# A change to a kernel

A Trainium2 kernel in Tile. Each change is traced through the code before it is run; then its result is given, and at the end why.

## The inputs

From the reference program:

~~~python
D_MODEL = 1024
BATCH = 1
SEQ = 1024
DEPTH = 2
CTX_LEN = 256
GRID_W = 64
D_MIX = D_MODEL
D_SSD = D_MIX // 2
SSD_HEAD_DIM = 64
SSD_HEADS = D_SSD // SSD_HEAD_DIM
SSD_GROUPS = 2
SSD_HPG = SSD_HEADS // SSD_GROUPS
SSD_STATE = 128
SSD_CONV = 3
SSD_CHUNK = 128
D_S5 = D_MIX - D_SSD
S5_CH = 16
S5_GROUPS = D_S5 // S5_CH
S5_STATE = 64
FFN_CONV = 3
D_FF = 2816
XBC_DIM = D_SSD + 2 * SSD_GROUPS * SSD_STATE
D_PROJ = D_SSD + XBC_DIM + 2 * SSD_HEADS + D_S5
NORM_EPS = 1e-6
kernel_name = 'hybrid_bidir_ssd_s5_flow_block'
~~~

The reference program's inputs, by name, type and shape:

~~~text
x: float32 [1, 1024, 1024]
c: float32 [1, 1024]
ctx: float32 [1, 256, 1024]
c_ctx: float32 [1024]
w_ada: float32 [2, 1024, 6144]
b_ada: float32 [2, 6144]
g_pre_mix: float32 [2, 1024]
g_post_mix: float32 [2, 1024]
g_pre_ffn: float32 [2, 1024]
g_post_ffn: float32 [2, 1024]
w_in: float32 [2, 1024, 2064]
ssd_conv_w: float32 [2, 3, 1024]
ssd_conv_b: float32 [2, 1024]
ssd_dt_bias: float32 [2, 2, 8]
ssd_a_log: float32 [2, 2, 8]
ssd_d: float32 [2, 8]
ssd_norm_g: float32 [2, 512]
s5_a_re: float32 [2, 2, 32, 64]
s5_a_im: float32 [2, 2, 32, 64]
s5_log_dt: float32 [2, 2, 32]
s5_b_re: float32 [2, 32, 64, 16]
s5_b_im: float32 [2, 32, 64, 16]
s5_c_re: float32 [2, 32, 16, 64]
s5_c_im: float32 [2, 32, 16, 64]
s5_d: float32 [2, 512]
s5_glu_w: float32 [2, 512, 512]
s5_glu_b: float32 [2, 512]
w_out: float32 [2, 1024, 1024]
ffn_w_up: float32 [2, 1024, 5632]
ffn_conv_w: float32 [2, 3, 5632]
ffn_conv_b: float32 [2, 5632]
ffn_w_down: float32 [2, 2816, 1024]
~~~

## The kernel

This version passes the check below. Parts that the changes do not touch are left out, as marked.

~~~python
import math
from contextlib import ExitStack
import concourse.bass as bass
import concourse.tile as tile
from concourse import mybir
from concourse._compat import with_exitstack
F32 = mybir.dt.float32
F32R = mybir.dt.float32r
I32 = mybir.dt.int32
AF = mybir.ActivationFunctionType
OP = mybir.AluOpType
AX = mybir.AxisListType
P = 128
D = 1024
KT = D // P
SEQ = 1024
CTX = 256
TOK = SEQ + CTX
DEPTH = 2
NCH = TOK // P
NG = 32
GP = 16
NS = 64
CH = 16
T8 = 8
GAP = 2
CA = TOK // 8 + GAP
EPS = 1e-6
MAGIC = 12582912.0
HB = 640
# ... lines 31 to 37 left out
        self.kern, self.eng, self.last = kern, eng, None
# ... lines 39 to 47 left out
class Kern:
# ... lines 49 to 51 left out
        self.pe, self.sp = Queue(self, tc.nc.tensor), Queue(self, tc.nc.sync)
        self.bg, self.fg, self.late, self.flags, self.fgn, self.ytb = [], [], [], set(), 1, 2
    def pools(self):
        tc, ctx = self.tc, self.ctx
        self.const = ctx.enter_context(tc.tile_pool(name="const", bufs=1))
        self.par = ctx.enter_context(tc.tile_pool(name="par", bufs=2))
# ... lines 58 to 62 left out
        self.dram = ctx.enter_context(tc.tile_pool(name="dram", bufs=1, space=bass.MemoryType.DRAM))
    def pool(self, name, bufs=1, **kw):
        return self.tc.tile_pool(name=name, bufs=bufs, reuse_waits="tile", **kw)
    def tick(self, n=1):
        for _ in range(n):
            late, self.late = self.late, []
            for k, f in late:
                if k:
                    self.late.append((k - 1, f))
                else:
                    f()
            for _ in range(self.fgn):
                while self.fg and next(self.fg[0], StopIteration) is StopIteration:
                    self.fg.pop(0)
            while self.bg:
                it = self.bg.pop(0)
                if next(it, StopIteration) is not StopIteration:
                    self.bg.append(it)
                    break
    def defer(self, k, f):
        self.late.append((k, f))
    def flush(self):
        while self.late:
            k, f = self.late.pop(0)
            f()
# ... lines 88 to 98 left out
        return self.pss.tile([P, 512], F32, name=name, tag="ps")
# ... lines 100 to 184 left out
    def s5_tables(self, l, pool, pa):
# ... lines 186 to 191 left out
        dcol = pool.tile([P, 4], F32, name="dcol")
# ... lines 193 to 273 left out
        T = dict(lam=lam, wt=self.dram.tile([P, GP, 2, 2, P], F32, name=f"wt{l}"),
                 ct=self.dram.tile([P, NG, 3 * P], F32, name=f"ct{l}"))
        self.T[l] = T
        return pw, cN, bb, dcol
    def s5_powers(self, par, j, n, rev, dg, G):
# ... lines 279 to 281 left out
        return a.rearrange("p k g -> p g k").unsqueeze(3).to_broadcast([P, G, n, CH])
    def s5_tabw(self, l, T, par, pool, engs):
        nc = self.nc
        pw, cN, bb, dcol = par
        G = 2
        def put(w, gs, d):
# ... lines 288 to 292 left out
            ws = pool.tile([P, G, 2 * P], F32, name="ws")
            nc.scalar.copy(ws.rearrange("p g n -> p (g n)"), ps)
            self.defer(1, lambda: self.sp.dma_start(T["wt"][:, gs, d].rearrange("p g j n -> p g (j n)"), ws))
        for e in range(GP // G):
            for d in range(2):
# ... lines 298 to 301 left out
                bq = lambda j: bb[:, j, d, gs].unsqueeze(2).to_broadcast([P, G, 8, CH])
                self.cmul(engs[d], w[0], w[1], self.s5_powers(par, 0, 8, d == 0, dg, G),
                          self.s5_powers(par, 1, 8, d == 0, dg, G), bq(0), bq(1), m[0], m[1])
                self.defer(0, lambda w=w, gs=gs, d=d: put(w, gs, d))
                yield
    def s5_tabc(self, l, T, par, pool, engs):
        nc, v = self.nc, self.nc.vector
        pw, cN, bb, dcol = par
        ct = T["ct"]
        kk = self.dram.tile([NG, CH, 15 * CH], F32, name=f"kk{l}")
        G = 2
# ... lines 313 to 330 left out
        def fold(pk, kks, q, d):
            pkv = pk[:, :P].rearrange("p (k c) -> p k c", c=CH)
            if d == 0:
                v.tensor_copy(kks[:, 7:15], pkv)
                v.scalar_tensor_tensor(kks[:, 7], self.eye16, dcol[:, q:q + 1], kks[:, 7], op0=OP.mult, op1=OP.add)
            else:
                v.tensor_copy(kks[:, 0:7], pkv[:, 0:7])
                v.tensor_tensor(kks[:, 7], pkv[:, 7], kks[:, 7], op=OP.add)
                self.defer(1, lambda: self.sp.dma_start(dap(kk, q * P * 240, [[240, P], [1, 240]]),
                                                        kks.rearrange("p k c -> p (k c)")))
        for q in range(4):
            kks = pool.tile([P, 15, CH], F32, name="kks")
            for d in range(2):
# ... lines 344 to 348 left out
                for e in range(2):
# ... lines 350 to 354 left out
                    cq = lambda j: cN[:, j, gs].unsqueeze(2).to_broadcast([P, G, 9, CH])
# ... lines 356 to 358 left out
                    self.defer(0, lambda cc=cc, pk=pk, d=d, g0=g0, e=e: put(cc, pk, d, g0, e))
                    if e == 1:
                        self.defer(0, lambda pk=pk, kks=kks, q=q, d=d: fold(pk, kks, q, d))
                    yield
        for _ in range(4):
            yield
        for s in range(T8):
            self.sp.dma_start(ct[s * CH:(s + 1) * CH, :, 2 * P:],
                              dap(kk, (7 - s) * CH, [[240, CH], [240 * CH, NG], [1, P]]))
    def s5_load(self, m, ud, ut, pool):
        U = pool.tile([P, 8, CA], F32, name="U8", bufs=2)
        for t in range(T8):
            self.sp.dma_start(U[t * CH:(t + 1) * CH],
                                   dap(ud, (m * P * T8 + t) * CA, [[T8 * CA, CH], [CH * T8 * CA, 8], [1, CA]]))
        self.defer(3, lambda: self.sp.dma_start(ut[:, 8 * m:8 * m + 8], U))
        return U
    def s5_inputs(self, T, m, U, X, pool):
        nc = self.nc
        for g in range(4 * m, 4 * m + 4):
            W = pool.tile([P, 2, 2, P], F32, name="tabW", bufs=2)
            self.sp.dma_start(W, T["wt"][:, g])
            for d in range(2):
                ps = self.psum()
                pv = ps[:, :2 * CA].rearrange("p (j c) -> p j c", j=2)
                for j in range(2):
                    for h in range(2):
                        self.pe.matmul(pv[h * NS:(h + 1) * NS, j], W[:, d, j, h * NS:(h + 1) * NS],
                                         U[:, 2 * (g % 4) + h], start=True, stop=True, tile_position=(0, h * NS))
                nc.scalar.copy(X[:, :, d * GP + g, 1 - d:1 - d + CA], pv)
        for d in range(2):
            self.s5_pairs(T, X, d, m, False)
    def s5_pairs(self, T, X, d, m, post, pool=None):
        v = self.nc.vector
        cs, n = CA + 1, CA // 2
# ... lines 393 to 397 left out
        lam = T["lam"][:, 0, :, d * GP + 4 * m:d * GP + 4 * m + 4].unsqueeze(3)
        lm = [lam[:, 0:1].to_broadcast([P, 2, 4, n]), lam[:, 1:3].to_broadcast([P, 2, 4, n])]
        t = pool.tile([P, 2, 4, n], F32, name="sp") if post else \
            self.wp.tile([P, 2, 4, n], F32, name="sp", tag="adaw", bufs=1)
# ... lines 402 to 404 left out
    def s5_scan(self, T, X, pool):
        v = self.nc.vector
        cs = CA + 1
# ... lines 408 to 410 left out
        lam = T["lam"][:, 1].rearrange("p r (d g) -> p r d g", d=2)
        lm = lam[:, 0:1].to_broadcast([P, 2, 2, GP]), lam[:, 1:3]
        nc_ = CTX // T8
        for s in range(CA // 2 - GAP // 2):
            if s == 0:
                continue
            if s < nc_ // 2:
                cf, cb = 2 * s + 2, nc_ - 2 - 2 * s
            else:
                cf = 2 * s + GAP + 2
                cb = CA - 2 - (2 * s - nc_)
            if s == nc_ // 2:
                v.tensor_copy(X[:, :, 0:GP, nc_ + GAP], X[:, :, 0:GP, nc_])
                v.tensor_copy(X[:, :, GP:, CA], X[:, :, GP:, 0])
            cur = col(cf, cb)
            t1 = pool.tile([P, 2, 2, GP], F32, name="sc1", bufs=2)
            t2 = pool.tile([P, 2, 2, GP], F32, name="sc2", bufs=2)
            v.tensor_tensor(t1, col(cf - 2, cb + 2), lm[0], op=OP.mult)
            v.tensor_tensor(t2, col(cf - 2, cb + 2, True), lm[1], op=OP.mult)
            v.tensor_tensor(cur, cur, t1, op=OP.add)
            v.tensor_tensor(cur, cur, t2, op=OP.add)
            yield
    def s5_save(self, X, xh, d):
        tail = self.sp.tail
        for h in range(2):
            for j in range(2):
                i = self.sp.dma_start(xh[:, h, j * NS:(j + 1) * NS, d].rearrange("g n c -> n g c"),
                                      X[h * NS:(h + 1) * NS, j, d * GP:(d + 1) * GP, d:d + CA])
                self.order(i, tail)
    def s5_out(self, T, ut, xh, yd, pool, c0=0):
        nc = self.nc
        n = CA - c0
# ... lines 443 to 456 stand in the diff
            if q < 0:
                yield
                continue
            C_, K_, U_, H_ = L.pop(q)
            if q % 4 == 0:
                Y = pool.tile([P, 8, CA], F32, name="Y8")
            r = 2 * (q % 2)
            ps = self.psum()
            pv = ps[:, :2 * CA].rearrange("p (j c) -> p j c", j=2)
            for h in range(2):
                self.pe.matmul(pv[:, h, c0:], K_[:, r + h], U_[:, r + h, c0:], start=True, stop=False)
                for d in range(2):
                    self.pe.matmul(pv[:, h, c0:], C_[:, h, d], H_[:, h, d, c0:], start=False, stop=d == 1)
            r = 2 * (q % 4)
            nc.scalar.copy(Y[:, r:r + 2, c0:], pv[:, :, c0:])
            if q % 4 == 3:
                for t in range(T8):
                    self.sp.dma_start(dap(yd, ((q // 4) * P * T8 + t) * CA + c0,
                                          [[T8 * CA, CH], [CH * T8 * CA, 8], [1, n]]),
                                      Y[t * CH:(t + 1) * CH, :, c0:])
            yield
    def params(self, l, q):
        nc, I, par = self.nc, self.I, self.par
        v = nc.vector
        pr = self.prs[l] = {}
# ... lines 482 to 485 left out
        off = {}
        for nm, n in segs:
            q.dma_start(rows[r:r + n], dap(I[nm], l * n * P, [[P, n], [1, P]]))
            off[nm] = r
            r += n
        yield
        ps = self.psum()
# ... lines 493 to 495 left out
        for nm, n in segs:
            pr[nm] = cols[:, off[nm]:off[nm] + n]
# ... lines 498 to 518 left out
        pr["dt_bias"], pr["dcol"] = small[:, 0:16], small[:, 32:36]
# ... lines 520 to 525 left out
    def cond(self):
# ... lines 527 to 530 left out
        ps = self.psum()
        self.pe.transpose(ps[:, :16], rows, self.ident[:16, :16])
        self.cv = self.const.tile([P, KT, 62], F32, name="cv")
        v.memset(self.cv, 0.0)
        nc.scalar.activation(self.cv[:, :, 30:32].rearrange("p k r -> p r k"),
                             ps[:, :16].rearrange("p (r k) -> p r k", r=2), AF.Silu)
    def ada(self, l, pr, blocks, tags, ahead, gap=0):
# ... lines 538 to 543 left out
        raws, ps = {}, None
        for n in range(len(todo) + ahead):
# ... lines 546 to 551 left out
            if n >= ahead:
                i, k2 = todo[n - ahead]
                raw = raws.pop(n - ahead)
                if ps is None:
# ... lines 556 to 561 left out
            for _ in range(1 + gap):
# ... lines 563 to 566 left out
        ps = self.psum()
# ... lines 568 to 571 left out
        v.tensor_tensor(pr["ada"][:, c0:c0 + 4 * nb].rearrange("p (i j) r -> p i j r", j=4),
                        ps[:, :4 * m].rearrange("p (j i r) -> p i j r", j=4, r=2),
                        pr["b_ada"][:, c0:c0 + 4 * nb].rearrange("p (i j) -> p i j", j=4).unsqueeze(3)
                        .to_broadcast([P, nb, 4, 2]), op=OP.add)
    def modvec(self, pr, which):
        v, par = self.nc.vector, self.par
        a = pr["ada"]
        def g(nm):
            return pr[nm].unsqueeze(2).to_broadcast([P, 8, 2])
# ... lines 581 to 589 left out
        pr[which] = t
    def split(self, src, nk, n=P, eng=None):
        nc = self.nc
        raw = self.wp.tile([P, KT * P], F32, name="raw")
        hi = self.wp.tile([P, KT * P], F32R, name="whi")
        lo = self.wp.tile([P, KT * P], F32R, name="wlo")
        m = nk * n
        self.sp.last = nc.sync.dma_start(raw[:, :m].rearrange("p (k n) -> p k n", n=n), src)
# ... lines 598 to 601 left out
    def mm3(self, ps, w, a, sl, first=True, last=True):
        mm = self.nc.tensor.matmul
        whi, wlo = w
        for k, (ahi, alo) in enumerate(a):
            mm(ps, whi[:, k], ahi[:, sl], start=first and k == 0, stop=False)
            mm(ps, whi[:, k], alo[:, sl], start=False, stop=False)
            i = mm(ps, wlo[:, k], ahi[:, sl], start=False, stop=last and k == len(a) - 1)
        self.pe.last = i
    def unit(self, n, dt=F32, name="un"):
        return self.act.tile([P, UN], dt, name=name, tag="act")[:, :n]
    def stats(self, xs, n, pool, bufs=3):
# ... lines 613 to 615 left out
        nc.scalar.activation(acc, xs[0], AF.Square)
        for x in xs[1:]:
# ... lines 618 to 622 left out
        ps = self.psum()
# ... lines 624 to 626 left out
        self.rstd(rs[:, :nt], ps[:, :nt], nt, len(xs) * P)
        R = acc
        yield
        for j0 in range(0, nt, 4):
            m = min(4, nt - j0)
            ps = self.psum()
            for j in range(m):
                self.pe.matmul(ps[:, j * P:(j + 1) * P], rs[:, j0 + j:j0 + j + 1].to_broadcast([P, P]), self.ident,
                                 start=True, stop=True)
            nc.scalar.copy(R[:, j0 * P:(j0 + m) * P], ps[:, :m * P])
        return R
    def segs(self, t0, n):
        c = max(0, min(CTX - t0, n))
        return [(slice(a, b), r) for a, b, r in ((0, c, 1), (c, n, 0)) if a < b]
    def prenorm(self, xs, blk, R, A, B, out, pool):
        nc, v = self.nc, self.nc.vector
        t0, n, _ = blk
        for k in range(KT):
            t = pool.tile([P, n], F32, name="pn_t", tag="nt")
            v.tensor_tensor(t, xs[k], R, op=OP.mult)
            for sl, r in self.segs(t0, n):
                nc.scalar.activation(t[:, sl], t[:, sl], AF.Identity, bias=B[:, k, r:r + 1], scale=A[:, k, r:r + 1])
            out.append(self.split_act(t, n))
            yield
    def split_act(self, t, n):
        hi, lo = self.unit(n, F32R, "ahi"), self.unit(n, F32R, "alo")
# ... lines 653 to 655 left out
    def postnorm(self, xs, blk, G, pool, save):
        nc, v = self.nc, self.nc.vector
        t0, n, _ = blk
        R = yield from self.stats(xs, n, pool)
        for k in range(KT):
            xk = pool.tile([P, n], F32, name="xk", tag="nt")
            self.sp.dma_start(xk, self.xd[:, k, t0:t0 + n])
            v.tensor_tensor(xs[k], xs[k], R, op=OP.mult)
            for sl, r in self.segs(t0, n):
                v.scalar_tensor_tensor(xs[k][:, sl], xs[k][:, sl], G[:, k, r:r + 1], xk[:, sl], op0=OP.mult, op1=OP.add)
            if save:
                self.sp.dma_start(self.xd[:, k, t0:t0 + n], xs[k])
            yield
    def load_block(self, blk, pool):
        nc = self.nc
        t0, n, _ = blk
        xt = pool.tile([P, KT, HB], F32, name="xt", tag="big", bufs=2)
        for j in range(n // P):
            t = self.wp.tile([P, D], F32, name="tok", tag="raw" if j % 2 else "whi")
            tok = t0 + j * P
            src = dap(self.I["ctx"], tok * D, [[D, P], [1, D]]) if tok < CTX else \
                dap(self.I["x"], (tok - CTX) * D, [[D, P], [1, D]])
            self.sp.dma_start(t, src)
            for h in range(2):
# ... lines 680 to 682 left out
                nc.scalar.copy(xt[:, 4 * h:4 * h + 4, j * P:(j + 1) * P], ps.rearrange("p (k t) -> p k t", k=4))
        return [xt[:, k] for k in range(KT)]
    def save_block(self, xs, blk):
        t0, n, _ = blk
        for k in range(KT):
            self.sp.dma_start(self.xd[:, k, t0:t0 + n], xs[k])
    def store_out(self, xs, blk, pool):
        nc = self.nc
        t0, n, _ = blk
        for j in range(n // P):
            for h in range(2):
                ps = self.psum()
                for k in range(4):
                    self.pe.transpose(ps[:, k * P:(k + 1) * P], xs[4 * h + k][:, j * P:(j + 1) * P], self.ident)
                ob = pool.tile([P, 512], F32, name="ob", tag="nt")
                nc.scalar.copy(ob, ps)
                self.sp.dma_start(dap(self.out, (t0 - CTX + j * P) * D + h * 512, [[D, P], [1, 512]]), ob)
            yield
    def win(self, l, c0, n=P):
        return dap(self.I["w_in"], l * D * 2064 + c0, [[2064, P], [P * 2064, KT], [1, n]])
    def proj(self, w, H, parts):
        for b, o, n in parts:
            ps = self.psm.tile([P, 512], F32, name="mm")[:, :n]
            self.mm3(ps, w, H[b], slice(o, o + n))
            yield b, BLK0[b][0] + o, n, ps
            self.tick()
    def proj_u(self, l, H, m, parts, ud, pool, eng):
        nc = self.nc
        w = self.split(self.win(l, 1552 + m * P), KT, eng=eng)
        for b, (c0, nc_) in enumerate(((0, HB // T8 + GAP), (HB // T8 + GAP, HB // T8))):
            ub = pool.tile([P, T8, 82], F32, name="ub", tag="cv", bufs=2)[:, :, :nc_]
            if b == 0:
                nc.gpsimd.memset(ub[:, :, CTX // T8:CTX // T8 + GAP], 0.0)
            for _, t0, n, ps in self.proj(w, H, [x for x in parts if x[0] == b]):
                c = t0 // T8 + (GAP if t0 >= CTX else 0) - c0
                nc.scalar.copy(ub[:, :, c:c + n // T8], ps.rearrange("p (c t) -> p t c", t=T8))
            self.defer(0, lambda b=ub, c0=c0, n=nc_: self.sp.dma_start(ud[m * P:(m + 1) * P, :, c0:c0 + n], b))
    def proj_dt(self, l, H, parts, dtT):
        nc, g = self.nc, self.nc.gpsimd
        raw = self.wp.tile([P, KT, 16], F32, name="rawdt", tag="raw")
        self.sp.dma_start(raw, self.win(l, 1536, 16))
        dhi = self.wp.tile([P, KT, P], F32R, name="dhi", tag="whi")
        dlo = self.wp.tile([P, KT, P], F32R, name="dlo", tag="wlo")
        g.memset(dhi.bitcast(F32), 0.0)
        g.memset(dlo.bitcast(F32), 0.0)
        for d in range(2):
            s = slice(32 * d, 32 * d + 8)
            nc.scalar.copy(dhi[:, :, s], raw[:, :, 8 * d:8 * d + 8])
            g.tensor_tensor(dlo[:, :, s], raw[:, :, 8 * d:8 * d + 8], dhi[:, :, s].bitcast(F32), op=OP.subtract)
# ... lines 732 to 743 stand in the diff
        m = -(-n // -(-n // 384))
        for a in range(0, n, m):
            c = min(m, n - a)
            t = pool.tile([P, 384], F32, name="cvt", bufs=2)[:, :c]
            b = o + a
            nc.scalar.activation(t, raw[:, b:b + c], AF.Identity, bias=pr["ssd_conv_b"][:, i:i + 1], scale=w[0])
            for k in (1, 2):
                x = raw[:, b + k:b + k + c]
                if pp:
                    p = pp.tile([P, 384], F32, name="cvp")[:, :c]
                    nc.scalar.activation(p, x, AF.Copy, scale=w[k])
                    g.tensor_tensor(t, t, p, op=OP.add)
                else:
                    v.scalar_tensor_tensor(t, x, w[k], t, op0=OP.mult, op1=OP.add)
            nc.scalar.activation(t, t, AF.Silu)
            self.defer(1, lambda t=t, a=a, c=c: self.sp.dma_start(xbc[4 + i, :, tok + a:tok + a + c], t))
    def proj_conv(self, l, H, i, parts, xbc, pr, halo, pool, pp):
        nc, g = self.nc, self.nc.gpsimd
        w = self.split(self.win(l, (4 + i) * P), KT, eng=nc.gpsimd)
        o = CTX + 2
        for b in range(2):
            part = [x for x in parts if x[0] == b]
            if not part:
                continue
# ... lines 768 to 776 left out
            for _, t0, n, ps in self.proj(w, H, part):
                p0 = t0 - HB + 2 if b else (1 if t0 < CTX else o + 1 + t0 - CTX)
                nc.scalar.copy(cv[:, p0:p0 + n], ps)
            if b:
                self.conv(cv, 0, HB + 1, i, HB - 1, xbc, pr, pool, pp)
            else:
                if ctx:
                    self.conv(cv, 0, CTX, i, 0, xbc, pr, pool, pp)
                n = HB - CTX
                self.conv(cv, o, n - 1, i, CTX, xbc, pr, pool, pp)
                g.tensor_copy(halo[:, i], cv[:, o + n - 1:o + n + 1])
    def ssd_pre(self, dtT, pr, cumr, keep, pool, S):
# ... lines 789 to 791 left out
        for j0, m in ((0, 3), (3, 2)):
# ... lines 793 to 795 left out
            for h in range(2):
                pvs.append((5 * h + j0, m, ps[:, :m * P].rearrange("p (c k) -> p c k", k=P)[:, :, 64 * h:64 * h + 40]))
# ... lines 798 to 800 left out
        for c0, m, pv in pvs:
            for d in range(2):
                v.tensor_tensor(v3(x)[:, c0:c0 + m, 8 * d:8 * d + 8], pv[:, :, 32 * d:32 * d + 8],
                                pr["dt_bias"][:, None, 8 * d:8 * d + 8].to_broadcast([P, m, 8]), op=OP.add)
# ... lines 805 to 817 left out
        v.scalar_tensor_tensor(v3(dA), v3(dt), -1.0, pr["ea"][:, None, :].to_broadcast([P, NCH, 16]),
                               op0=OP.mult, op1=OP.mult)
        yield
        ps = self.psum()
# ... lines 822 to 827 left out
        ps = self.psum()
# ... lines 829 to 839 left out
        ps = self.psum()
# ... lines 841 to 850 left out
    def ssd_xe(self, xs, c, d, S, pool):
        xe = pool.tile([P, 8, 64], F32, name="xe", tag="yt", bufs=self.ytb)
        self.nc.gpsimd.tensor_tensor(xe, xs.rearrange("p (h e) -> p h e", h=8),
                                     S["te"][:, c, d].unsqueeze(2).to_broadcast([P, 8, 64]), op=OP.mult)
        return xe
    def ssd_sum(self, bt, xe):
        ps = self.psum()
# ... lines 858 to 861 left out
    def ssd_state(self, cs, S, xbc, dr, pool):
        nc = self.nc
        XB, XT, XE = {}, {}, {}
        hb = None
        for t in range(len(cs) + 3):
            if t < len(cs):
                c = cs[t]
                XB[t] = pool.tile([P, 6, P], F32, name="xb", bufs=2)
                self.sp.dma_start(XB[t], xbc[4:10, :, c * P:(c + 1) * P].rearrange("m p t -> p m t"))
            t -= 1
            if 0 <= t < len(cs):
                c, xb = cs[t], XB.pop(t)
                xt = XT[t] = pool.tile([P, 768], F32, name="xs", bufs=3)
# ... lines 875 to 877 left out
                nc.scalar.copy(xt[:, :512], ps)
# ... lines 879 to 881 left out
                nc.scalar.copy(xt[:, 512:], ps[:, :2 * P])
                if c != 2:
                    XE[t] = self.ssd_xe(xt[:, :512], c, 1, S, pool)
            t -= 1
            if 0 <= t < len(cs):
                c, xt = cs[t], XT.pop(t)
                self.sp.dma_start(dr["xt"][c], xt)
                if c != 2:
                    hb = self.ssd_chain(self.ssd_sum(xt[:, 512:], XE.pop(t)), hb, c, 1, S, pool, "hb")
                    self.defer(1, lambda c=c, hb=hb: self.sp.dma_start(dr["hb"][c], hb))
            yield
    def ssd_chain(self, cur, prev, c, d, S, pool, tag):
# ... lines 894 to 896 left out
        et = S["etot"][:, c, d].unsqueeze(2).to_broadcast([P, 8, 64])
        if prev is None:
# ... lines 899 to 901 left out
            nc.scalar.copy(t, cur)
            g.tensor_tensor(v8(h), v8(prev), et, op=OP.mult)
            g.tensor_tensor(h, h, t, op=OP.add)
        else:
            g.tensor_tensor(v8(h), v8(prev), et, op=OP.mult)
            v.tensor_tensor(h, cur, h, op=OP.add)
        return h
    def ssd_loads(self, c, dr, xbc, out, pool):
        nc = self.nc
        C = dict(c=c)
        C["xt"] = pool.tile([P, 768], F32, name="xso", bufs=3)
        self.sp.dma_start(C["xt"], dr["xt"][c])
        if out:
            C["R"] = []
            for d in range(2):
                R = pool.tile([P, 8, P], F32, name="R", bufs=5)
                self.sp.dma_start(R, dap(dr["cum"], (c * 16 + d * 8) * P, [[0, P], [P, 8], [1, P]]))
                C["R"].append(R)
            C["bc"] = pool.tile([P, 4, P], F32, name="bc", bufs=3)
            self.last = self.sp.dma_start(C["bc"], xbc[8:12, :, c * P:(c + 1) * P].rearrange("m p t -> p m t"))
        return C
    def ssd_first(self, C, hf, S, xbc, dr, pool):
        nc, v = self.nc, self.nc.vector
        c, xt = C["c"], C["xt"]
        C["hf"] = hf
        if c < NCH - 1:
            hf = self.ssd_chain(self.ssd_sum(xt[:, 512:], self.ssd_xe(xt[:, :512], c, 0, S, pool)), hf, c, 0, S, pool, "hf")
        if "R" in C:
            C["zx"] = pool.tile([P, 8, P], F32, name="zx", bufs=2)
            self.sp.dma_start(C["zx"], xbc[0:8, :, c * P:(c + 1) * P].rearrange("m p t -> p m t"))
            C["hb"] = None
            if c != 1:
                C["hb"] = pool.tile([P, 512], F32, name="hbl", bufs=2)
                self.sp.dma_start(C["hb"], dr["hb"][0 if c == NCH - 1 else c + 1])
            cb = self.psum()
            for g in range(2):
                self.pe.matmul(cb[:, g * P:(g + 1) * P], C["bc"][:, g], C["bc"][:, 2 + g], start=True, stop=True)
            C["ec"] = []
            for d, hp in ((0, C["hf"]), (1, C["hb"])):
                R = C["R"][d]
                ec = pool.tile([P, 4, P], F32, name="ec", bufs=4)
                if hp is not None:
                    for h in range(2):
                        nc.scalar.activation(ec[h * 64:(h + 1) * 64], R[h * 64:(h + 1) * 64, h::2], AF.Exp)
                for h in range(8):
                    v.scalar_tensor_tensor(R[:, h], R[:, h], S["lcum"][:, c, d, h:h + 1], self.mask[:, d],
                                             op0=OP.subtract, op1=OP.min)
                nc.scalar.activation(R, R, AF.Exp)
                C["ec"].append(ec)
        if "R" in C:
            M, E = C["R"]
            v.tensor_tensor(M, M, E, op=OP.add)
            for g in range(2):
                v.tensor_tensor(M[:, 4 * g:4 * g + 4], M[:, 4 * g:4 * g + 4],
                                cb[:, None, g * P:(g + 1) * P].to_broadcast([P, 4, P]), op=OP.mult)
        return hf
    def ssd_second(self, C, pr, yp, pool):
        nc, v = self.nc, self.nc.vector
        M, xs, zx, bc = C["R"][0], C["xt"], C["zx"], C["bc"]
        yd = self.psum()
        for h in range(8):
            o = (h % 2) * 64
            self.pe.matmul(yd[o:o + 64, (h // 2) * P:(h // 2 + 1) * P], xs[:, h * 64:(h + 1) * 64], M[:, h],
                             start=True, stop=True, tile_position=(0, o))
        v4 = lambda a: a.rearrange("p (k t) -> p k t", k=4)
        Y = pool.tile([P, 4, P], F32, name="Y", tag="yt", bufs=self.ytb)
        nc.gpsimd.tensor_tensor(Y, zx[:, 4:8], pr["dcol"].unsqueeze(2).to_broadcast([P, 4, P]), op=OP.mult)
        v.tensor_tensor(Y, v4(yd), Y, op=OP.add)
        for hp, ec in zip((C["hf"], C["hb"]), C["ec"]):
            if hp is None:
                continue
            yo = self.psum()
            for k in range(4):
                self.pe.matmul(yo[:, k * P:(k + 1) * P], hp[:, k * P:(k + 1) * P], bc[:, 2 + k // 2],
                                 start=True, stop=True)
            v.tensor_tensor(ec, v4(yo), ec, op=OP.mult)
            v.tensor_tensor(Y, Y, ec, op=OP.add)
        nc.gpsimd.tensor_tensor(yp, Y, zx[:, 0:4], op=OP.mult)
    def ssd_norm(self, yp, tok, Y, blks, pr, pool):
        v = self.nc.vector
        R = yield from self.stats([yp[:, k] for k in range(4)], 2 * P, pool, 2)
        for b, (t0, n, _) in enumerate(blks):
            a, e = max(tok, t0), min(tok + 2 * P, t0 + n)
            if a >= e:
                continue
            sl = slice(a - tok, e - tok)
            for k in range(4):
                v.scalar_tensor_tensor(Y[b][k][:, a - t0:e - t0], yp[:, k, sl], pr["ssd_norm_g"][:, k:k + 1], R[:, sl],
                                       op0=OP.mult, op1=OP.mult)
    def s5_gate(self, l, yd, t0, segs, pieces, Y, pr):
        nc, v = self.nc, self.nc.vector
        tot = sum(n for _, n in segs)
        G, GS = [], []
        for k in range(4):
            g = self.unit(tot, name="g5")
            for o, n in segs:
                c0 = (t0 + o) // T8 + (GAP if t0 + o >= CTX else 0)
                self.sp.dma_start(g[:, o:o + n].rearrange("p (t c) -> p t c", t=T8),
                                  yd[k * P:(k + 1) * P, :, c0:c0 + n // T8])
            G.append(g)
        yield
        for k in range(4):
            nc.scalar.activation(G[k], G[k], AF.Gelu_apprx_tanh)
            GS.append(self.split_act(G[k], tot))
        yield
        for m in range(4):
            w = self.split(dap(self.I["s5_glu_w"], l * 512 * 512 + m * P, [[512, P], [P * 512, 4], [1, P]]), 4, eng=nc.gpsimd)
            s = self.unit(tot, name="sg")
            for si, o, n in pieces:
                ps = self.psm.tile([P, 512], F32, name="mm")[:, :n]
                self.mm3(ps, w, GS, slice(o, o + n))
                nc.scalar.activation(s[:, o:o + n], ps, AF.Tanh, bias=pr["hglu_b"][:, m:m + 1], scale=0.5)
                v.scalar_tensor_tensor(s[:, o:o + n], s[:, o:o + n], 1.0, G[m][:, o:o + n], op0=OP.add, op1=OP.mult)
            for o, n in segs:
                nc.scalar.activation(Y[4 + m][:, o:o + n].rearrange("p (c t) -> p c t", t=T8),
                                     s[:, o:o + n].rearrange("p (t c) -> p c t", t=T8), AF.Copy, scale=0.5)
            yield
    def wout(self, l, blk, y, new, mt):
        nc = self.nc
        a = [self.split_act(y[k], blk[1]) for k in range(KT)]
        for m in range(KT):
            w = self.split(dap(self.I["w_out"], l * D * D + m * P, [[D, P], [P * D, KT], [1, P]]), KT)
            out = new()
            mt.append(out)
# ... lines 1026 to 1030 left out
    def ffn(self, l, blk, h2, new, pr, pool, ng):
        nc, v = self.nc, self.nc.vector
        t0, n, pieces = blk
# ... lines 1034 to 1038 left out
        for i in range(ng):
            e = j + (nt - j) // (ng - i)
            groups.append(list(range(j, e)))
            j = e
        def up_tile(j):
            half = []
            for s in range(2):
                ft = s * nt + j
                w = self.split(dap(self.I["ffn_w_up"], l * D * F + ft * P, [[F, P], [P * F, KT], [1, P]]), KT, eng=nc.gpsimd if s or l else None)
                c = pool.tile([P, n], F32, name="fc", bufs=self.fcb)
                for o, m in pieces:
                    row = CTX if t0 + o < CTX else 64
# ... lines 1051 to 1053 left out
                    nc.scalar.activation(cp, ps, AF.Identity, bias=f[3][:, ft:ft + 1], scale=f[1][:, ft:ft + 1])
# ... lines 1055 to 1060 left out
                half.append(c)
                self.tick()
            nc.scalar.activation(half[0], half[0], AF.Silu)
# ... lines 1064 to 1069 left out
        for gi, grp in enumerate(groups):
# ... lines 1071 to 1076 left out
            for m in range(KT):
                w = self.split(dap(self.I["ffn_w_down"], (l * self.dff + grp[0] * P) * D + m * P,
                                   [[D, P], [P * D, len(grp)], [1, P]]), len(grp), eng=nc.gpsimd)
                if gi == 0:
                    acc.append(new())
                self.tick()
# ... lines 1083 to 1090 left out
    def mods(self, l, cbs, which, par=False, gap=0):
        if par:
            yield from self.params(l, self.sp)
        yield from self.ada(l, self.prs[l], cbs, ("adaw",), 1, gap)
        for w in which:
            self.modvec(self.prs[l], w)
    def chain(self, l, blk, mt, out, pool):
        pr = self.prs[l]
        yield from self.postnorm(mt, blk, pr["G1"], pool, True)
        R = yield from self.stats(mt, blk[1], pool)
        yield from self.prenorm(mt, blk, R, pr["A2"], pr["ada"][:, 24:32], out, pool)
    def s5_setup(self, l, side, engw, engc):
        pt = self.stack.enter_context(self.pool(f"tp{l}", side=side))
        with self.pool(f"s5a{l}", side=side) as pa:
            tp = yield from self.s5_tables(l, pt, pa)
        yield from self.s5_wtab(l, tp, side, engw)
        yield from self.s5_ctab(l, tp, side, engc)
    def s5_wtab(self, l, tp, side, eng):
        with self.pool(f"s5w{l}", side=side) as pb:
            yield from self.s5_tabw(l, self.T[l], tp, pb, eng)
            for _ in range(4):
                yield
    def s5_ctab(self, l, tp, side, eng):
        with self.pool(f"s5c{l}", side=side) as pb:
            yield from self.s5_tabc(l, self.T[l], tp, pb, eng)
    def open_keep(self, l):
        es = ExitStack()
        return es, es.enter_context(self.pool(f"keep{l}", side="right"))
    def layer(self, l, H):
        nc, dr = self.nc, self.dram
        pr = self.prs[l]
        last = l == DEPTH - 1
        g = nc.gpsimd
        blks = BLK1 if last else BLK0
        ud = dr.tile([512, T8, CA], F32, name=f"ud{l}")
        yd = dr.tile([512, T8, CA], F32, name=f"yd{l}")
        xh = dr.tile([GP, 2, P, 2, CA], F32, name=f"xh{l}")
        ut = dr.tile([P, NG, CA], F32, name=f"ut{l}")
        xbc = dr.tile([12, P, TOK], F32, name=f"xbc{l}")
        ds = dict(xt=dr.tile([NCH, P, 768], F32, name=f"xt{l}"), hb=dr.tile([NCH, P, 512], F32, name=f"hb{l}"),
                  cum=dr.tile([NCH * 16, P], F32, name=f"cum{l}"))
        p0, p1 = [[(b, o, n) for o, n in BLK0[b][2]] for b in range(2)]
        pz = [(0, CTX, HB - CTX)] + p1 if last else p0 + p1
# ... lines 1134 to 1136 left out
        S = {}
        with self.pool(f"in{l}", side="right") as pool:
            conv = lambda i, p, pp=None: self.proj_conv(l, H, i, p, xbc, pr, halo, pool, pp)
            for i in range(4):
                conv(i, p0)
            if l:
                while self.fg:
                    self.tick()
                self.flush()
# ... lines 1146 to 1148 left out
            X = px.tile([P, 2, 32, CA + 1], F32, name="X")
            T = self.T[l]
            dtT = self.unit(HB, name="dtT")
            with self.pool(f"u{l}") as pu:
                load = lambda m: self.s5_load(m, ud, ut, pu)
                put = lambda m, U: self.s5_inputs(T, m, U, X, pu)
                u = lambda m: self.proj_u(l, H, m, p0 + p1, ud, pool, g)
                u(0)
                u(1)
                U = [load(0)]
                u(2)
                while "tabw" in self.flags:
                    self.tick()
                put(0, U[0])
                U.append(load(1))
                u(3)
                put(1, U[1])
                U.append(load(2))
                self.proj_dt(l, H, p0 + p1, dtT)
                put(2, U[2])
                U.append(load(3))
                conv(4, p0 + p1)
                put(3, U[3])
                self.flush()
            nc.gpsimd.memset(X[:, :, 0:GP, 0], 0.0)
            def recur():
                yield from self.s5_scan(T, X, px)
                for d in range(2):
                    for m in range(4):
                        self.s5_pairs(T, X, d, m, True, post)
                        yield
            scan = recur()
            def go(n):
                for _ in range(n):
                    next(scan, None)
            post = lefts.enter_context(self.pool(f"sp{l}"))
            with self.pool(f"cp{l}") as pp, self.pool(f"pre{l}") as p2:
                sg = self.ssd_pre(dtT, pr, ds["cum"], keep, p2, S)
                next(sg)
                for i, p in ((5, p0 + p1), (6, pz), (7, pz)):
                    go(10)
                    conv(i, p, pp)
                    next(sg, None)
            while "tabs" in self.flags:
                self.tick()
            self.flush()
        if l == 0:
            self.tabs.close()
        with self.pool(f"inb{l}", side="right") as pool:
            with self.pool(f"cq{l}", 2) as pp:
                for i in range(4):
                    go(10)
                    conv(i, p1, pp)
            go(200)
        wz = lambda m: self.split(self.win(l, m * P), KT, eng=g)
        with self.pool(f"za{l}", side="right") as pool, self.pool(f"st{l}") as p3:
            self.ytb = 3
# ... lines 1206 to 1215 stand in the diff
        lefts.close()
# ... lines 1217 to 1233 stand in the diff
        bg = work()
        def fill(it, n):
            for _ in range(n):
                next(it, None)
        pl = pool
        pool = rights.enter_context(self.pool(f"ssd{l}", side="right"))
        self.ytb = 3
        hf, norms = None, []
        for t in range(NCH + 2):
            if t + 1 < NCH and t + 1 not in C:
                C[t + 1] = self.ssd_loads(t + 1, ds, xbc, t + 1 >= first, pl)
            if t < NCH:
                hf = self.ssd_first(C[t], hf, S, xbc, ds, pool)
            for i in norms:
                next(i, None)
            c = t - 1
            if first <= c < NCH:
                if c % 2 == 0:
                    yp = pool.tile([P, 4, 2 * P], F32, name="yp", bufs=2)
                self.ssd_second(C[c], pr, yp[:, :, (c % 2) * P:(c % 2 + 1) * P], pool)
                if c % 2:
                    norms.append(self.ssd_norm(yp, (c - 1) * P, Y, blks, pr, pool))
# ... lines 1256 to 1262 stand in the diff
        rights.close()
        pn = es.enter_context(self.pool(f"n{l}", 3))
        pm = es.enter_context(self.pool(f"m{l}", 8))
        new = lambda: pm.tile([P, blks[0][1]], F32, name="acc")
        mt1, H2 = [], [[], []]
        it, ch = self.wout(l, blks[1], Y[1], new, mt1), self.chain(l, blks[0], mt, H2[0], pn)
        for _ in range(7):
            fill(it, 1)
            fill(ch, 3)
        for i in (it, ch):
            fill(i, 100)
        self.before = es
        self.stack = fs = ExitStack()
        pg = fs.enter_context(self.pool(f"f{l}", 2))
        self.fgn = 2
        self.fg = [self.chain(l, blks[1], mt1, H2[1], pn)]
        if not last:
            self.bg += [self.flag("A1", self.mods(1, range(4), ("A1",), True)),
                        self.s5_setup(1, "right", (g, g), (g, g))]
        self.fcb = 4 if last else 3
        H = [[], []]
        def finish(b, acc):
            blk = blks[b]
            yield from self.postnorm(acc, blk, pr["G2"], pn, not last)
            if last:
                yield from self.store_out(acc, blk, pn)
            else:
                R = yield from self.stats(acc, blk[1], pn)
                yield from self.prenorm(acc, blk, R, self.prs[1]["A1"], self.prs[1]["ada"], H[b], pn)
        for b, blk in enumerate(blks):
            acc = self.ffn(l, blk, H2[b], new, pr, pg, 3 if last else 5)
            if not last:
                while "A1" in self.flags:
                    self.tick()
                if b == 0:
                    self.bg.append(self.mods(1, range(4, 12), ("G1", "A2", "G2")))
            self.fg.append(finish(b, acc))
        while self.bg or last and self.fg:
            self.tick()
        self.flush()
        fs.close()
        return H
    def run(self):
# ... lines 1306 to 1308 left out
        self.xd = self.dram.tile([P, KT, TOK], F32, name="xd")
        self.prs = [None] * 2
        self.T = [None] * 2
        H = [[], []]
# ... lines 1313 to 1315 left out
        pt = self.tabs.enter_context(self.pool("tp0", side="right"))
        def run(it):
            try:
                while True:
                    next(it)
            except StopIteration as e:
                return e.value
        with self.pool("r0", side="right") as pool, self.pool("nr0", 3, side="right") as p2, self.pool("s5a0") as pa:
            par = self.params(0, g)
            next(par)
            xt = self.load_block(BLK0[0], pool)
            self.cond()
            it = self.ada(0, self.prs[0], range(4), ("raw", "wlo", "adaw", "raw", "wlo"), 5)
            for _ in range(8):
                next(it)
            next(par)
            st = self.stats(xt, HB, p2)
            next(st)
            for _ in range(3):
                next(it)
            next(st)
            for _ in range(3):
                next(it)
            R = run(st)
# ... lines 1340 to 1342 left out
            run(self.prenorm(xt, BLK0[0], R, *a, H[0], p2))
            tb = self.s5_tables(0, pt, pa)
            next(tb)
            xt1 = self.load_block(BLK0[1], pool)
            st = self.stats(xt1, HB, p2)
            next(st)
            run(par)
            next(tb)
            R = run(st)
            tp = run(tb)
            run(self.prenorm(xt1, BLK0[1], R, *a, H[1], p2))
            self.save_block(xt, BLK0[0])
            self.save_block(xt1, BLK0[1])
        tabc = self.flag("tabs", self.s5_ctab(0, tp, "right", (g, v)))
        def tabw():
            yield from self.s5_wtab(0, tp, "right", (g, v))
            self.fg.append(tabc)
        self.fg = [self.flag("tabw", tabw())]
        self.bg = [self.mods(0, range(4, 12), ("G1", "A2", "G2"), False, 1)]
        for l in range(DEPTH):
            H = self.layer(l, H)
# ... lines 1364 to 1372 left out
def kernel(**inputs):
# ... lines 1374 to 1376 left out
    from concourse import mybir as _mybir
    from concourse.bass_utils import run_bass_kernel_spmd as _run
# ... lines 1379 to 1385 left out
    for i, (shape, dtype) in enumerate(_OUTS):
        dt = _mybir.dt.from_np(_np.dtype(dtype))
        outs.append(nc.dram_tensor(f"out_{i}_dram", shape, dt, kind="ExternalOutput").ap())
# ... lines 1389 to 1392 left out
~~~

## The check

Each version is built for the chip and then run in the instruction-level simulator with its race detector on. The run must end, and the outputs must be finite and agree with the reference within bounds. A version can fail by a data race, a semaphore race, a deadlock, NaN or inf, wrong values, a read of memory that it has not written, or a refusal by the build. The simulator fills memory that was never written with NaN and refuses most reads of bytes that still belong to an earlier tile. Tile gives a tile its slot at its first write; tiles of one tag take their slots in the order in which the code first writes them, while other ready work may be reordered; a deadlock over slots is found when the kernel is built.

## Change 1, to the kernel above

~~~diff
--- before.py
+++ after.py
@@ -443,14 +443,14 @@
         L = {}
         for q in range(GP + 2):
             if q < GP:
-                C = pool.tile([P, 2, 2, P], F32, name="tabC", bufs=3)
+                C = self.unit(4 * P, name="tabC").rearrange("p (g d m) -> p g d m", g=2, d=2)
                 self.sp.dma_start(C.rearrange("p g d m -> p g (d m)"), T["ct"][:, 2 * q:2 * q + 2, :2 * P])
                 if q % 2 == 0:
-                    K = pool.tile([P, 4, P], F32, name="tabK", bufs=3)
+                    K = self.unit(4 * P, name="tabK").rearrange("p (g m) -> p g m", g=4)
                     self.sp.dma_start(K, T["ct"][:, 2 * q:2 * q + 4, 2 * P:])
-                    U = pool.tile([P, 4, CA], F32, name="U4", bufs=3)
+                    U = self.unit(4 * CA, name="U4").rearrange("p (g c) -> p g c", c=CA)
                     self.sp.dma_start(U, ut[:, 2 * q:2 * q + 4])
-                H = pool.tile([P, 2, 2, CA], F32, name="H", bufs=3)
+                H = self.unit(4 * CA, name="H").rearrange("p (h d c) -> p h d c", h=2, d=2)
                 self.sp.dma_start(H, xh[q].rearrange("h n d c -> n h d c"))
                 L[q] = C, K, U, H
             q -= 2
@@ -732,12 +732,19 @@
         for _, t0, n, ps in self.proj((dhi, dlo), H, parts):
             h = t0 // HB
             nc.scalar.copy(dtT[64 * h:64 * h + 64, t0 - h * HB:t0 - h * HB + n], ps[:64])
-    def proj_z(self, l, H, m, w, parts, xbc, pool, bufs=2, q=None):
+    def proj_z(self, l, H, m, w, parts, xbc, pool, tanh=False):
         nc = self.nc
         for _, t0, n, ps in self.proj(w, H, parts):
-            zb = pool.tile([P, 384], F32, name="zb", tag="cvt", bufs=bufs)[:, :n]
-            nc.scalar.activation(zb, ps, AF.Silu)
-            self.defer(0, lambda t0=t0, n=n, zb=zb: (q or self.sp).dma_start(xbc[m, :, t0:t0 + n], zb))
+            zb = pool.tile([P, 384], F32, name="zb", tag="cvt", bufs=2)[:, :n]
+            if tanh:
+                zt = pool.tile([P, 384], F32, name="zt")[:, :n]
+                nc.scalar.activation(zt, ps, AF.Tanh, scale=0.5)
+                nc.scalar.activation(zb, ps, AF.Copy, scale=0.5)
+                nc.vector.scalar_tensor_tensor(zb, zt, 1.0, zb, op0=OP.add, op1=OP.mult)
+            else:
+                nc.scalar.activation(zb, ps, AF.Silu)
+            self.defer(0, lambda t0=t0, n=n, zb=zb: self.sp.dma_start(xbc[m, :, t0:t0 + n], zb))
+            yield
     def conv(self, raw, o, n, i, tok, xbc, pr, pool, pp):
         nc, v, g = self.nc, self.nc.vector, self.nc.gpsimd
         w = [pr["ssd_conv_w"][:, 8 * k + i:8 * k + i + 1] for k in range(3)]
@@ -1206,10 +1213,12 @@
             ws = [wz(0), wz(1)]
             st = self.ssd_state([1, 0] + list(range(NCH - 1, 1, -1)), S, xbc, ds, p3)
             self.fg, self.fgn = [st], 2
-            self.proj_z(l, H, 0, ws[0], pz, xbc, pool)
+            for _ in self.proj_z(l, H, 0, ws[0], pz, xbc, pool):
+                pass
             for d in range(2):
                 self.s5_save(X, xh, d)
-            self.proj_z(l, H, 1, ws[1], pz, xbc, pool)
+            for _ in self.proj_z(l, H, 1, ws[1], pz, xbc, pool):
+                pass
             while self.fg:
                 self.tick()
             self.flush()
@@ -1217,17 +1226,17 @@
         pool = rights.enter_context(self.pool(f"ssda{l}", side="right"))
         first = 0 if not last else 2
         C = {c: self.ssd_loads(c, ds, xbc, c >= first, pool) for c in range(first + 2)}
-        with self.pool(f"zb{l}", side="right") as p2, self.pool(f"so{l}") as p3:
-            self.fg = [self.s5_out(T, ut, xh, yd, p3, CTX // T8 + GAP if last else 0)]
-            for m in (2, 3):
-                self.proj_z(l, H, m, wz(m), pz, xbc, p2, 3, g)
-            while self.fg:
-                self.tick()
-            self.flush()
         self.fgn = 1
-        Y = [[self.unit(n, name="Y") for _ in range(KT)] for _, n, _ in blks]
-        mt = []
+        Y, mt = [], []
         def work():
+            with self.pool(f"zb{l}") as p2:
+                for m in (2, 3):
+                    yield from self.proj_z(l, H, m, wz(m), pz, xbc, p2, True)
+                self.flush()
+            for _, n, _ in blks:
+                Y.append([self.unit(n, name="Y") for _ in range(KT)])
+            with self.pool(f"so{l}") as p2:
+                yield from self.s5_out(T, ut, xh, yd, p2, CTX // T8 + GAP if last else 0)
             for b, (t0, n, ps) in enumerate(blks):
                 sg = ps if b == 0 else [(0, n)]
                 yield from self.s5_gate(l, yd, t0, sg, [(0, o, c) for o, c in ps], Y[b], pr)
@@ -1256,7 +1265,7 @@
             if t == 9:
                 fill(bg, 100)
                 bg = self.wout(l, blks[0], Y[0], lambda: self.unit(blks[0][1], name="mt"), mt)
-            fill(bg, (2, 4, 4, 4, 4, 4, 4, 3, 3, 3, 3, 2)[t])
+            fill(bg, (4, 4, 5, 5, 4, 4, 4, 4, 4, 3, 3, 2)[t])
         for i in norms:
             fill(i, 5)
         fill(bg, 100)
~~~

### Trace

1. Hunks in diff order.
 - `s5_out`: the loads `C`, `K`, `U`, `H` move from own tags with `bufs=3` to `self.unit`, the shared tag "act"; widths 512, 512, 4*162 = 648 and 648 fp32.
 - `proj_z`: becomes a generator, gains a `tanh` form with a new tile `zt`, and drops `bufs` and `q`; its stores go to `xbc[m]` on SP.
 - The calls for m = 0, 1 are drained by `for _ in ...: pass`.
 - m = 2, 3, the `Y` list and `s5_out` move from before the SSD loop into `work()`.
 - The counts of `fill(bg, ...)` change.

2. Do the reshaped operands of `s5_out` still fit their users? `C_[:, h, d]` is [P, 128] from "p (g d m)", 2*2*128 = 512. `K_[:, r + h]` has r + h up to 3 of 4. `U_[:, r + h, c0:]` and `H_[:, h, d, c0:]` each give [P, 162 - c0]. CA = 1280/8 + 2 = 162, so 4*CA = 648. `unit` slices `[:, :n]` from a tile of width `UN`. The definition of `UN` is left out; 648 must not exceed it for the rearrange to hold. Nothing printed settles this, so it stays a small open risk of a build refusal.

3. Can the "act" slots lock up? The `bufs` of that pool is left out, so the total cannot be formed. Printed order helps in part: the z projections that read the layer's `H` are drained before `s5_out` starts inside `work()`, so its last readers are issued by then. Each `L.pop(q)` entry is last read two trips after its load, so at most three `C` and three `H` live at once, plus two `K` and two `U`. No cycle is shown by the printed lines.

4. Is the tanh form right and legal? `zt = tanh(0.5 x)`, `zb = 0.5 x`, then `(zt + 1.0) * zb` = 0.5x(1 + tanh(x/2)), which is x*sigmoid(x), the same as Silu. The activations are ScalarE reads of PSUM written to SBUF; the last is VectorE with both tensor inputs in SBUF starting at partition 0, so the two-quadrant hazard in the Trainium skill's VectorE page does not arise. The in-place `zb` has identical input and output patterns. This closes.

5. Does the deferred store of a `zb` always get issued? `defer(0, ...)` is followed by proj_z's `yield`; on the next `next`, `proj` resumes at `self.tick()`, which runs `f()` at k = 0. The last part's store runs in the same way before `proj` ends, and `self.flush()` follows. The lambda binds `t0`, `n`, `zb` by default arguments, and `m` is fixed within each call of proj_z. This closes.

6. Is `proj_z` really run for m = 0, 1? As a generator it needs iteration, and both calls stand in `for _ in ...: pass`. The stores to `xbc[0]` and `xbc[1]` are thus issued, with `self.flush()` after. This closes.

7. Is `Y` filled before `ssd_norm` indexes `Y[b][k]`? In layer 0 `pz = p0 + p1`. `BLK0` is left out, but each part must fit the 384-column `zb`, so 1280 tokens need at least four parts; with four per m the z stage has 8 yields. The ninth `next` appends `Y`. The fills are 4, 4, 5: the ninth falls in t = 2. The first norm is appended at t = 2 (c = 1) and is first advanced at t = 3, before that trip's fill. With the four-part split, `Y` exists by then.

8. Who writes rows 2 and 3 of `xbc`, and who reads them first? Writers: only `proj_z` with m = 2, 3, through `self.sp.dma_start(xbc[m, :, t0:t0 + n], zb)`; `conv` writes `xbc[4 + i, ...]`, which is rows 4 to 11, and m = 0, 1 write rows 0 and 1. Reader: `ssd_first` issues `self.sp.dma_start(C["zx"], xbc[0:8, :, c * P:(c + 1) * P]...)`, and that range includes rows 2 and 3. `ssd_state` reads rows 4:10 and the `bc` load reads 8:12, so those two are not concerned.

9. The loop by hand, layer 0, `first = 0`, so every C has "R".
 - Before the loop: `bg = work()` only creates the generator; none of its body runs. The lines from there to `for t in range(NCH + 2)` call no `fill`.
 - t = 0: `ssd_loads(1)` was already done by `C = {...range(first + 2)}`. `ssd_first(C[0], ...)` takes the branch `if "R" in C` and issues the zx load for tokens 0..127 of rows 0..7. Nothing has written rows 2 and 3. Only at the end of the trip does `fill(bg, 4)` start m = 2.
 - t = 1: with four parts, the four steps reach the last part of m = 2, whose store is still deferred; m = 3 has not begun. The zx load for tokens 128..255 reads row 3 unwritten.
 - t = 2: eight steps have passed, and the stores of m = 3 are issued except the last, deferred one. Row 3 of tokens 256..383 is there, so chunk 2 is sound.
 - t = 9: c = 9, both rows complete after the flush in the ninth step.
 A finer split of the parts would only delay these writes.

10. Could ordering by Tile rescue t = 0? Tile tracks RAW, WAR and WAW by the access history in code order. The read of `xbc` rows 2:4 comes first in that order, so the later z store becomes a WAR successor of the load and waits for it. The load cannot see the z values on any schedule. For the same reason this is not a race: the pair is ordered, but the wrong way round. `xbc0` is a DRAM tile of its own name, and layer 0 is its first use, so no older z values lie there.

11. Where do the bytes go? The zx load itself is a plain DMA copy. Then `ssd_second` at t = 1 computes `nc.gpsimd.tensor_tensor(yp, Y, zx[:, 0:4], op=OP.mult)`, so planes 2 and 3 of `yp` for chunk 0 take whatever the never-written DRAM held. The simulator fills such memory with NaN, so `yp` holds NaN. `ssd_norm` squares and sums all four planes in `stats`, so `R` is NaN for those tokens and every `Y[0][k]`, k < 4, there becomes NaN. `wout` spreads it over all channels.

12. Layer 1, briefly: `first = 2`, so C[0] and C[1] have no "R" and issue no zx load. `pz` starts at token 256 and has three parts per m, so fills of 4 and 4 give eight steps against six z yields: both rows are written before t = 2 reads them. The fill counts suit layer 1, not layer 0.

13. Weighing. The certain fault is the layer 0 zx load at t = 0 (and t = 1) ahead of the writers of `xbc[2]` and `xbc[3]`, on every schedule. The width `UN` and the "act" slot count are only unseen possibilities. The cause is a read of unwritten DRAM; as such memory is filled with NaN rather than refused, the forecast is that it shows as NaN carried through zx and `yp`. A report as an unwritten read is the near alternative.

Verdict before the run: it produces NaN or inf (chance of passing: 4 in 100).

### Result

The version produced NaN or inf.

~~~text
NonfiniteError: xbc0_835 has 32768 nan elements, 25%
~~~

## Trying a fix

Step 9 found this fault. In `xbc0_835`, 32768 elements are rows 2 and 3 times 128 partitions times 128 tokens, 25% of the eight-row zx load at t = 0. The first parts of both rows must be stored before the loop, so six steps move ahead of it.

~~~diff
--- before.py
+++ after.py
@@ -1249,4 +1249,5 @@
         self.ytb = 3
         hf, norms = None, []
+        fill(bg, 6)
         for t in range(NCH + 2):
             if t + 1 < NCH and t + 1 not in C:
@@ -1266,5 +1267,5 @@
                 fill(bg, 100)
                 bg = self.wout(l, blks[0], Y[0], lambda: self.unit(blks[0][1], name="mt"), mt)
-            fill(bg, (4, 4, 5, 5, 4, 4, 4, 4, 4, 3, 3, 2)[t])
+            fill(bg, (1, 1, 5, 5, 4, 4, 4, 4, 4, 3, 3, 2)[t])
         for i in norms:
             fill(i, 5)
~~~

With the likely four parts, the first of 256 tokens, step six issues the first store of row 3, which serves t = 0 and t = 1. Eight steps still precede t = 2, so later order stays as it was. Layer 1 finishes its z rows sooner. The earlier version got through the build, which speaks for `UN` and the slots. A different left-out split, or a fault that the NaN hid, is the remaining risk. Chance of passing: 85 in 100.

The patched version passed the check.

The run confirms that six steps before the loop supply both rows in time; it was not run on a chip. The forecast marks the split as likely; the count six rests on that guess at `BLK0`. The patch places those six steps ahead of the whole loop in code order, in layer 1 too, where `first = 2` made that unnecessary. The new counts 1 and 1 keep eight steps before t = 2. No other printed place needs mending.

## Why change 1 failed

The rule is that a load sees only writes that the code places before it: Tile orders a later store behind the load. `fill(bg, ...)` stands at the end of the trip, so in the layer whose first zx load falls at t = 0, the z stores that cover chunk 0 in rows 2 and 3 must be issued ahead of that load, and no fill inside the loop comes early enough. In the passing kernel the removed block ran both `proj_z` calls and `self.flush()` there.

A chip would be harmed too: by the code's order, the load for chunk 0 can never see its z rows 2 and 3, whatever DRAM holds (not run).

The trace in hindsight. The forecast of the trace was right. Step 9 decided it, and step 8's list of writers supports it. Step 13's "it shows as NaN carried through zx and `yp`" is false: the message names the DRAM source, so the propagation of step 11 was not what was reported. Row 3 alone would give 12.5%, so the share points to t = 0 rather than t = 1. Steps 2 and 3 rested on left-out lines (`UN`, the "act" slots); the patched version keeps those loads and passes, so both doubts close. Steps 7, 9 and 12 assumed the split in `BLK0`.

To carry over. When a producer is moved from before a loop into a generator that the loop advances, count the steps taken before each read of what it writes, up to the step that issues the deferred store, separately for each layer whose loop start or part count differs.
